# A change to a kernel

A Trainium2 kernel in raw Bass. Each change is traced through the code before it is run; then its result is given, and at the end why.

## The inputs

From the reference program:

~~~python
D_MODEL = 2048
BATCH = 1
SEQ = 256
DEPTH = 1
CHUNK = 64
D_MIX = D_MODEL
NORM_EPS = 1e-6
DSA_WIDTH = D_MIX // 2
DSA_HEAD_DIM = 128
DSA_HEADS = DSA_WIDTH // DSA_HEAD_DIM
IDX_HEADS = 16
IDX_DIM = 64
TOPK_MAX = 256
ROPE_THETA = 10000.0
RWKV_WIDTH = D_MIX - DSA_WIDTH
RWKV_HEAD_DIM = 64
RWKV_HEADS = RWKV_WIDTH // RWKV_HEAD_DIM
DECAY_LORA = 64
AICL_LORA = 64
GATE_LORA = 160
GN_EPS = 64e-5
N_GROUPS = 4
EXPERTS_PER_GROUP = 4
N_EXPERTS = N_GROUPS * EXPERTS_PER_GROUP
TOP_K_IN_GROUP = 2
D_EXPERT = 512
DSA_SPLITS = (DSA_WIDTH, DSA_WIDTH, DSA_WIDTH, IDX_HEADS * IDX_DIM, IDX_DIM, IDX_HEADS)
RWKV_SPLITS = (RWKV_WIDTH, DECAY_LORA, RWKV_WIDTH, RWKV_WIDTH, AICL_LORA, GATE_LORA)
DSA_COLS = sum(DSA_SPLITS)
RWKV_COLS = sum(RWKV_SPLITS)
IN_COLS = DSA_COLS + RWKV_COLS
A_HEADS = 8
A_EXPAND = 128
A_HEAD_V = 128
A_WIDTH = A_HEADS * A_EXPAND
A_CHUNK = 16
B_GROUPS = ((128, 1), (512, 4), (2048, 16))
B_HEADS_PER_GROUP = 4
B_HEAD_DIM = 64
C_WIDTH = 768
def setup_inputs(seed=0):
    out = dict(first_inputs(seed))
    for name, value in second_inputs(seed + 1).items():
        if name != "x":
            out[name + "_2"] = value
    return out
def setup_inputs(seed=0):
    import zlib
    import numpy as np
    out = dict(_drawn_inputs(seed))
    spreads = {}
    factors = {'q_gain': 7.277,
     'k_gain': 8.0,
     'k_k': 22.336,
     'k_a': 3.0,
     'ln_x_w': 6.824,
     'ln_x_b': 26.91,
     'b_route_group': 8.0,
     'b_route_expert': 29.315,
     'rel_bias_2': 49.662,
     'mix_norm_pre_2': 5.194,
     'mix_norm_post_2': 86.251,
     'b_gate_2': 37.926,
     'hgrn_norm_w_2': 53.989,
     'conv_b_2': 64.0,
     'conv_ln_g_2': 200.0,
     'conv_ln_b_2': 200.0,
     'mlp_norm_pre_2': 21.656,
     'mlp_norm_post_2': 88.651,
     'g_ffn': 4.797}
    for name, (base, spread) in spreads.items():
        noise = np.random.default_rng([zlib.crc32(name.encode()), seed]).standard_normal(out[name].shape)
        drawn = base * np.exp(spread * noise) if base else spread * noise
        out[name] = __import__('jax').numpy.asarray(drawn.astype(out[name].dtype))
    for name, factor in factors.items():
        out[name] = (out[name] * factor).astype(out[name].dtype)
    return out
~~~

## The kernel

This version passes the check below. Parts that the changes do not touch are left out, as marked.

~~~python
from contextlib import ExitStack
import numpy as np
import concourse.bass as bass
from concourse import mybir
F32 = mybir.dt.float32
F32R = mybir.dt.float32r
U32 = mybir.dt.uint32
ALU = mybir.AluOpType
ACT = mybir.ActivationFunctionType
AX = mybir.AxisListType
P = 128
D = 2048
S = 256
T = S // P
KT = D // P
RING = 8
FEW = 4
KC = 4
NB = 512
HD, NH = 128, 8
IH, ID = 16, 64
AW = NH * HD
# ... lines 23 to 30 left out
NG, EPG = 4, 4
NE = NG * EPG
FE = 512
SLICES = 16
GH, GK = 8, 128
GW = GH * GK
BH, BD = 12, 64
# ... lines 38 to 40 left out
CT = CW // P
# ... lines 42 to 76 left out
    half = width // 2
    inv = np.float32(10000.0) ** (-np.arange(half, dtype=np.float32) * np.float32(2.0 / width))
    ang = (np.arange(S, dtype=np.float32)[:, None] * inv[None, :]).astype(np.float32)
    both = np.stack([np.cos(ang.astype(np.float64)), np.sin(ang.astype(np.float64))])
# ... lines 81 to 111 left out
        self.engine, self.sem, self.n = engine, sem, 0
# ... lines 113 to 126 left out
    def load(self, sp, slot, src, k, cols=NB, view=None):
# ... lines 128 to 130 left out
    def first(self, sp, src, slots=RING, begin=0, view=None):
# ... lines 132 to 135 left out
    def rest(self, sp, src, iters, body, slots=RING):
        per, base = body // slots, [n - 1 for n in self.loads]
# ... lines 138 to 147 left out
    def done(self, engine, j, i, body, slots=RING):
        engine.wait_ge(self.free[j % slots], i * (body // slots) + (self.uses[j % slots] + j // slots + 2))
    def used(self, iters, body, slots=RING):
# ... lines 151 to 154 left out
    def __init__(self, stage, ring, act, body, ready=None, slots=RING, width=NB, view=None):
        self.view = ring.buf if view is None else view
        self.ring, self.act, self.body, self.nc = ring, act, body, stage.chip.nc
        self.ready, self.slots = ready is not None, slots
        self.w = [stage.sb(f"w_{n}", [P, 4, self.HALF, width], F32R) for n in ("hi", "lo")]
        self.a = ready if self.ready else [stage.sb(f"a_{n}", [P, KT, S], F32R) for n in ("hi", "lo")]
        self.hi_done, self.lo_done, self.half_used, self.act_hi, self.act_lo = (
            stage.sem(n) for n in ("hi_done", "lo_done", "half_used", "act_hi", "act_lo"))
    def parts(self, k, t):
        tt = slice(t * P, (t + 1) * P)
        return self.a[0][:, k, tt], self.a[1][:, k, tt]
    def begin_scalar(self, sc, cols=lambda j: NB):
# ... lines 167 to 171 left out
    def begin_vector(self, ve, cols=lambda j: NB):
# ... lines 173 to 189 left out
    def chunks(self, make, engine, i, first, last, cols=lambda j: NB):
# ... lines 191 to 196 left out
    def done(self, engine, j, i=0):
        self.ring.done(engine, j, i, self.body, self.slots)
    def half_done(self, engine, j):
        engine.wait_ge(self.half_used, j + 3)
    def hi_half(self, sc, j, half, i, cols=NB):
        ring, slot = self.ring, j % self.slots
# ... lines 203 to 210 left out
    def hi(self, sc, j, i, cols=NB):
        for half in range(2):
            self.hi_half(sc, j, half, i, cols)
    def lo_half(self, ve, j, half, i, cols=NB):
# ... lines 215 to 218 left out
    def lo(self, ve, j, i, cols=NB):
        for half in range(2):
            self.lo_half(ve, j, half, i, cols)
    def use_half(self, pe, j, half, out, parts, k0, first, last, cols=NB, tiles=T, i=0):
# ... lines 223 to 233 left out
    def use(self, pe, j, i, out, parts, k0, first, last, cols=NB, tiles=T):
        if not self.ready:
            pe.wait_ge(self.act_lo, k0 // KC + 1)
        for half in range(2):
            self.use_half(pe, j, half, out, parts, k0, first and half == 0, last and half == 1, cols, tiles, i)
# ... lines 239 to 255 left out
class Chip:
    def __init__(self, nc, ctx, dram):
# ... lines 258 to 260 left out
        self.ring = Ring(nc, lambda n: ctx.enter_context(nc.semaphore(n)),
                         ctx.enter_context(nc.sbuf_tensor("ring", [P, RING, KC, NB], F32)))
        self.cols = ctx.enter_context(nc.sbuf_tensor("cols", [P, P], F32))
        self.warm = ctx.enter_context(nc.sbuf_tensor("warm", [P, 1], F32))
    def c(self, name):
        at, n = COL[name]
# ... lines 267 to 280 left out
    def sb(self, name, shape, dt=F32):
        return self.ctx.enter_context(self.chip.nc.sbuf_tensor(f"{self.name}_{name}", shape, dt))
    def sem(self, name):
        self.sems.append(self.chip.nc.alloc_semaphore(f"{self.name}_{name}"))
        return self.sems[-1]
    def steps(self, engine, name):
        return Steps(engine, self.sem(name))
CC = {}
# ... lines 289 to 295 left out
    nc, ring, d = chip.nc, chip.ring, chip.dram
    with Stage(chip, "par") as st:
        rows = st.sb("rows", [P, P])
# ... lines 299 to 334 left out
    def __init__(self, chip, st, x, y, sums, out, gain, shift=None):
        self.chip, self.x, self.y, self.sums, self.out, self.gain, self.shift = chip, x, y, sums, out, gain, shift
# ... lines 337 to 345 left out
        nc, step = self.chip.nc, Steps(ve, self.dve)
# ... lines 347 to 350 left out
        at = slice(q * NB, (q + 1) * NB)
# ... lines 352 to 395 left out
class Modulation:
# ... lines 397 to 401 left out
        at = CC["c_2"][0]
        self.c = lambda k: chip.cols[:, at + k:at + k + 1].broadcast_to([P, 32])
        self.bank = lambda part: chip.psum[:, 7]
# ... lines 405 to 442 left out
        ring = self.chip.ring
# ... lines 444 to 446 left out
        ring, n = self.chip.ring, (upto - self.start) // RING
        ring.loads, ring.uses = [x + n - 1 for x in self.loads], [x + n for x in self.uses]
# ... lines 449 to 452 left out
    def use(self, pe, n):
        ring, nc = self.chip.ring, self.chip.nc
        for j in range(self.used, self.used + n):
            part, k = divmod(j, KT)
            if k == 0 and part:
                pe.wait_ge(self.copied, part)
            pe.wait_ge(ring.full[j % RING], 16 * (self.uses[j % RING] + (j - self.start) // RING + 1))
            self.product(pe, j, ring.buf[:, j % RING]).then_inc(ring.free[j % RING], 1)
        self.used += n
# ... lines 462 to 467 left out
    def leave(self, sc):
        last = self.left * KT + KT - 1
# ... lines 470 to 482 left out
def rwkv(chip, mixT, x1, vt, bonus, ada):
    nc, d, bank = chip.nc, chip.dram, chip.psum
# ... lines 485 to 492 left out
    half = lambda i: slice(H * i, H * i + H)
    heads = lambda a: a.rearrange("p t (h c) -> p t h c", h=RH)
    with Stage(chip, "rw") as st:
# ... lines 496 to 510 left out
        rows = pool_[:, 7168:7168 + 3 * AW].rearrange("p (j n) -> p j n", j=3)
        gup, gup2 = vt[:, 0:AW], vt[0:LG - P, AW:2 * AW]
        low = pool_[:, 10240:10240 + 4 * S].rearrange("p (j s) -> p j s", j=4)
# ... lines 514 to 540 left out
        at = lambda r0, a, n: d["proj1"][r0:r0 + S, DSA_COLS + a:DSA_COLS + a + n].rearrange("(t p) n -> p t n", p=P)
        mu_of = lambda a, n: row(d["rwkv_shift_mix"][:, a:a + n])
        with nc.Block() as block:
            @block.sync
            def _(sp):
# ... lines 546 to 556 left out
                sp.dma_start(rows[:, 0], row(d["k_k"])).then_inc(rows_in, 16)
                sp.dma_start(rows[:, 1], row(d["k_a"])).then_inc(rows_in, 16)
# ... lines 559 to 563 left out
                sp.dma_start(rows[:, 2], row(d["r_k"].rearrange("a h c -> a (h c)"))).then_inc(rk_in, 16)
# ... lines 565 to 569 left out
            def _(po):
                step = Steps(po, pool_dve)
                nc.gpsimd.memset(low[LW:LW + 1, 0:2], 1.0).then_inc(ones_in, 1)
# ... lines 573 to 583 left out
            def _(ve):
# ... lines 585 to 638 left out
                wide = lambda n, m: over(over(mask(n), 1, m), 1, 2)
                for f in range(8):
# ... lines 641 to 650 left out
                    nc.vector.tensor_tensor(to, src[:, :, :, H:], wide("rw_upto", 4), ALU.mult).then_inc(masked, 1)
                ve.wait_ge(n_set, 1)
                for t in range(T):
                    ve.wait_ge(prod, 9 + t)
                    src = bank[:, t * 2:t * 2 + 2].rearrange("p h (q n) -> p h q n", q=Q)
                    nc.vector.copy_predicated(five(N_)[:, t], wide("inv0", Q).bitcast(U32), src).then_inc(masked, 1)
# ... lines 657 to 682 left out
            def _(sc):
# ... lines 684 to 687 left out
                for j, n in enumerate((LW, LA, P, LG - P)):
                    nc.scalar.copy(low[0:n, j], bank[0:n, j, 0:S]).then_inc(small, 1)
# ... lines 690 to 707 left out
                for dst, sign in ((fall, -1.0), (grow[:], 1.0)):
                    for t in range(T):
                        ins = nc.scalar.activation(two(dst)[:, t], c4[:, t], ACT.Exp, scale=sign)
                    ins.then_inc(act, 1)
# ... lines 712 to 720 left out
                for i in range(FILLS):
                    sc.wait_ge(xs, i + 1)
                    nc.scalar.copy(quarter(X, i % QUARTERS), bank[:, i % 2]).then_inc(xs_left, 1)
                sc.wait_ge(ys, FILLS)
                for g in range(QUARTERS):
                    sc.wait_ge(av, g + 1)
                    nc.scalar.copy(quarter(Av, g), bank[:, g]).then_inc(av_left, 1)
                for g in range(QUARTERS):
                    sc.wait_ge(ga, g + 1)
                    nc.scalar.copy(quarter(Ga, g), bank[:, 4 + g]).then_inc(ga_left, 1)
# ... lines 731 to 937 left out
ORDER_OUT = [(0, 0), (0, 1), (1, 0), (1, 1), (0, 2), (0, 3), (1, 2), (1, 3)] + [(b, c) for b in (2, 3) for c in range(KC)]
def mix_output(chip, mixT, x1, vt, bonus, ada, weights, next_weights):
    nc, d, ring, bank = chip.nc, chip.dram, chip.ring, chip.psum
    body, turns_at, spare = len(ORDER_OUT), 3, 8
# ... lines 942 to 946 left out
    last = lambda b: max(j for j, at in enumerate(ORDER_OUT) if at[0] == b)
    spare_slot = lambda n: FEW + n % FEW
    ada.end(72)
    with Stage(chip, "wout") as st:
        split = Split(st, ring, mixT, body, slots=FEW)
# ... lines 952 to 956 left out
        with nc.Block() as block:
# ... lines 958 to 1003 left out
            def _(sc):
                hi = lambda first, end: split.chunks(split.hi, sc, 0, first, end)
# ... lines 1006 to 1025 left out
            def _(ve):
# ... lines 1027 to 1034 left out
                nc.vector.tensor_tensor(heads(y), heads(y), over(stat[:], 3, RN), ALU.subtract).then_inc(centred, 1)
# ... lines 1036 to 1060 left out
                for j in range(5, body + 2):
                    if j < body:
                        lo(j, j + 1)
                    if j - 2 in [last(b) for b in range(D // NB)]:
                        if j - 2 == last(0):
                            ve.wait_ge(x_in, 16)
                        leave(ORDER_OUT[j - 2][0])
        ring.used(1, body, FEW)
        for s in range(FEW, RING):
            ring.uses[s] += spare // FEW
# ... lines 1071 to 1076 stand in the diff
        self.w, self.b = st.sb("w", [P, KT, NG + NE]), st.sb("b", [P, NG + NE])
        self.masks = st.sb("masks", [P, NCONST - RT0])
        self.w_in, self.b_in, self.masks_in = (st.sem(n) for n in ("w_in", "b_in", "masks_in"))
    def load(self, sp):
# ... lines 1081 to 1086 left out
def normed_parts(chip, name, x, y, parts, gain, ada, inputs):
    nc, bank = chip.nc, chip.psum
    with Stage(chip, name) as st:
        mean, scale, tmp = st.sb("mean", [P, T]), st.sb("scale", [P, T]), st.sb("tmp", [P, T])
        summed, dve, asked, rooted, scaled, turned, hi_made, lo_made = (
            st.sem(n) for n in ("summed", "dve", "asked", "rooted", "scaled", "turned", "hi_made", "lo_made"))
        groups = KT // 2
        src = lambda k: bank[:, k // 2 % 4, k % 2 * S:(k % 2 + 1) * S]
        with nc.Block() as block:
# ... lines 1096 to 1100 left out
            def _(sc):
# ... lines 1102 to 1104 left out
                for g in range(groups):
                    sc.wait_ge(turned, g + 1)
                    for k in (2 * g, 2 * g + 1):
                        ins = nc.scalar.activation(parts[0][:, k], src(k), ACT.Identity, scale=gain[:, k:k + 1])
                    ins.then_inc(hi_made, 1)
            @block.vector
            def _(ve):
# ... lines 1112 to 1117 left out
                for g in range(groups):
                    ve.wait_ge(hi_made, g + 1)
                    for k in (2 * g, 2 * g + 1):
                        ins = nc.vector.scalar_tensor_tensor(parts[1][:, k], src(k), gain[:, k:k + 1],
                                                             parts[0][:, k].bitcast(F32), ALU.mult, ALU.subtract)
                    ins.then_inc(lo_made, 1)
            @block.tensor
            def _(pe):
                ada.use(pe, 8)
                pe.wait_ge(scaled, T)
                for g in range(groups):
                    if g >= 4:
                        pe.wait_ge(lo_made, g - 3)
# ... lines 1131 to 1133 left out
                                                 chip.c("ident"))
                    mm.then_inc(turned, 1)
class Routing:
# ... lines 1137 to 1143 stand in the diff
    n_up, one, last = 8, 12, len(ROUNDS) - 1
    group = [sp.value_load(rt.order[0:1, r:r + 1], min_val=0, max_val=NG - 1) for r in range(NG)]
    def chunk(i, j):
        s, q = divmod(j - n_up, one)
        if s < 0:
            s, q = 0, j
        elif s < last and q < n_up:
            s = s + 1
        else:
            q = q if s == last else q - n_up
            return source(2, group[ROUNDS[s][0]] * EPG + ROUNDS[s][1], q)
        return source(q // KC, group[ROUNDS[s][0]] * EPG + ROUNDS[s][1], q % KC)
    return chunk
def route(chip, y, rt, back, gain, ada, inputs, source):
    nc, d, bank = chip.nc, chip.dram, chip.psum
    N = NG + NE
    with Stage(chip, "route") as st:
        w, b, masks, w_in, b_in, masks_in = inputs.w, inputs.b, inputs.masks, inputs.w_in, inputs.b_in, inputs.masks_in
        w_parts = [st.sb(f"w_{n}", [P, KT, N], F32R) for n in ("hi", "lo")]
# ... lines 1163 to 1169 left out
        size, rank, of = st.sb("size", [P, NG]), st.sb("rank", [P, NG]), st.sb("of", [P, NG, NG])
# ... lines 1171 to 1174 left out
        y_hi, y_lo = (st.sb(f"y_{n}", [P, T, D], F32R) for n in ("hi", "lo"))
# ... lines 1176 to 1185 left out
        gather = lambda k: bank[:, spare[k % 4], 0:SLOTS]
        with nc.Block() as block:
# ... lines 1188 to 1192 left out
            def _(pe):
# ... lines 1194 to 1217 left out
                def gather_in(k):
                    if k >= 4:
                        pe.wait_ge(lo_made, k - 3)
# ... lines 1221 to 1236 left out
                for r in range(1, NG):
                    for t in range(T):
                        mm = nc.tensor.matmul(bank[0:CAP[r], 1, r * EPG:(r + 1) * EPG], exact[:, t, block_of(r)],
                                              ep[:, t], start=(t == 0), stop=(t == T - 1))
                mm.then_inc(backs, 1)
                for k in range(8, KT):
                    gather_in(k)
            @block.scalar
            def _(sc):
                sc.wait_ge(w_in, 32)
                nc.scalar.copy(w_parts[0][:], w[:]).then_inc(w_hi, 1)
                for t in range(T):
                    nc.scalar.copy(y_hi[:, t], y[:, t]).then_inc(y_cast, 1)
                sc.wait_ge(gone, 1)
                nc.scalar.activation(gp[:], gp[:], ACT.Exp).then_inc(exps, 1)
                sc.wait_ge(gone, 2)
                nc.scalar.activation(ep[:], ep[:], ACT.Exp).then_inc(exps, 1)
# ... lines 1254 to 1260 stand in the diff
                step = Steps(ve, dve)
                ve.wait_ge(w_hi, 1)
                nc.vector.tensor_tensor(w_parts[1][:], w[:], w_parts[0][:].bitcast(F32), ALU.subtract).then_inc(w_lo, 1)
                for t in range(T):
                    ve.wait_ge(y_cast, t + 1)
                    nc.vector.tensor_tensor(y_lo[:, t], y[:, t], y_hi[:, t].bitcast(F32), ALU.subtract).then_inc(y_left, 1)
# ... lines 1267 to 1274 left out
                step(nc.vector.tensor_tensor(gp[:], g, over(gmax[:], 2, NG), ALU.subtract))
# ... lines 1276 to 1312 left out
                for t in range(T):
                    for r in range(1, NG):
                        step(nc.vector.tensor_scalar(slots[:, t, block_of(r)], slot[:, 0:CAP[r]], where[:, t, r:r + 1],
# ... lines 1316 to 1331 left out
                step(nc.vector.tensor_tensor(share[:], share[:], gsum[:], ALU.mult))
                step(nc.vector.tensor_tensor(ep[:], ep[:], over(share[:], 2, EPG), ALU.mult))
                ve.sem_inc(weighed, 1)
                step(nc.vector.tensor_scalar(mine[:], mine[:], 1.0, None, ALU.is_equal))
# ... lines 1336 to 1351 stand in the diff
    last = len(ROUNDS) - 1
    body = len(ROUNDS) * one
    base = lambda s: n_up + s * one
# ... lines 1355 to 1360 stand in the diff
        split = Split(st, ring, None, body, ready=rt.parts)
        heT = [st.sb(f"heT_{n}", [P, KC, S], F32R) for n in ("hi", "lo")]
        n_mod = 6 * KT
        mod_rows, mod_bias = (mod[0:n_mod, n * P:(n + 1) * P] for n in range(2))
        mod_in, mod_dve, mod_turned, mod_made, squared = (
# ... lines 1366 to 1377 stand in the diff
            @block.sync
            def _(sp):
                chunk = expert_chunk(sp, rt, source)
# ... lines 1381 to 1383 left out
                ring.rest(sp, chunk, 1, body)
                ring.first(sp, next_weights, FEW)
            @block.tensor
# ... lines 1387 to 1393 stand in the diff
                def down(s, j0, ended=None, behind=None):
                    pe.wait_ge(heT_lo, s + 1)
                    for b in range(4):
                        if behind is not None and b == (1 if rank(s) == 0 else 2):
                            pe.wait_ge(returned, 4 * rank(behind))
                        if b == 1 and s:
# ... lines 1400 to 1406 stand in the diff
                def turn_he(s):
                    n = rows(s)
                    pe.wait_ge(he_done, s + 1)
                    for k in range(KC):
                        for t in range(tiles(s)):
                            at = (k % 2 * T + t if rank(s) == 0 else k) * P
                            mm = nc.tensor.transpose(bank[:, 4 + (k // 2 if rank(s) == 0 else 0), at:at + n],
# ... lines 1414 to 1420 stand in the diff
                    if b > 1:
                        pe.wait_ge(returned, 4 * (r - 1) + b - 1)
                    for t in range(T):
                        mm = nc.tensor.matmul(bank[:, low_bank + b % 2 * 2 + t], back[0:n, r - 1, t * P:(t + 1) * P],
# ... lines 1425 to 1431 left out
                for s in range(last):
                    ended = s - 1 if s and ends(s - 1) else None
                    up(s + 1, base(s), ended)
                    if ended is not None:
                        pe.wait_ge(returned, 4 * rank(ended) - 1)
                    if s == 0:
                        pe.wait_ge(mod_made, 1)
                    down(s, base(s) + n_up, behind=ended)
                    pe.wait_ge(added, 4 * s + (3 if rank(s) == 0 else tiles(s + 1)))
                    turn_he(s + 1)
                down(last, base(last), last - 1)
            @block.scalar
            def _(sc):
                hi = lambda j0, first, end: split.chunks(split.hi, sc, 0, j0 + first, j0 + end)
# ... lines 1446 to 1452 stand in the diff
                        for k in range(2):
                            ins = nc.scalar.copy(heT[0][:, 2 * k:2 * k + 2], flat(k))
                    else:
                        ins = nc.scalar.copy(heT[0][:, :, 0:rows(s)], one_tile[:, :, 0:rows(s)])
                    ins.then_inc(heT_hi, 1)
                hi(0, 0, 6)
                f(0, 3)
                hi(0, 6, n_up + 2)
                for s in range(last):
# ... lines 1462 to 1468 stand in the diff
                for b in range(4):
                    sc.wait_ge(returned, 4 * (rank(last - 1) - 1) + b + 1)
                    for t in range(T):
                        if b:
                            sc.wait_ge(squared, T * (b - 1) + t + 1)
                        nc.scalar.activation(he[:, t], x1[:, t, b * NB:(b + 1) * NB], ACT.Square,
                                             accum_out=squares[:, t, b:b + 1]).then_inc(squared, 1)
# ... lines 1476 to 1483 stand in the diff
                        ins = nc.vector.scalar_tensor_tensor(he[0:n, t], he[0:n, t], share, bank[0:n, 2 + t],
                                                             ALU.mult, ALU.mult)
                    ins.then_inc(he_done, 1)
                def turned_lo(s):
                    ve.wait_ge(heT_hi, s + 1)
                    if rank(s) == 0:
                        for k in range(2):
                            ks = slice(2 * k, 2 * k + 2)
# ... lines 1492 to 1504 stand in the diff
                        ins = nc.vector.tensor_copy(sums[0:n, cols], bank[0:n, low(s, b)])
                    else:
                        ve.wait_ge(added, 4 * s)
                        ins = nc.vector.tensor_tensor(sums[0:n, cols], sums[0:n, cols], bank[0:n, low(s, b)], ALU.add)
                    ins.then_inc(added, 1)
                def give_back(s, b, low_bank):
                    cols, at = slice(b * NB, (b + 1) * NB), low_bank + b % 2 * 2
                    ve.wait_ge(placed, 4 * (rank(s) - 1) + b + 1)
                    if low_bank == 0:
                        ve.wait_ge(added, 4 * last + b + 1)
                    nc.vector.tensor_tensor(x1[:, :, cols], x1[:, :, cols], bank[:, at:at + 2], ALU.add).then_inc(returned, 1)
                lo(0, 0, n_up)
# ... lines 1517 to 1519 left out
                lo(0, n_up, n_up + 2)
# ... lines 1521 to 1524 left out
                for part, name in ((1, "mix_norm_pre_2"), (4, "mlp_norm_pre_2")):
                    g, c0 = modc[:, part * KT:(part + 1) * KT], CC[name][0]
                    step(nc.vector.scalar_tensor_tensor(g, g, 1.0, chip.cols[:, c0:c0 + KT], ALU.add, ALU.mult))
                for s in range(last):
                    turned_lo(s)
                    for b in range(4):
# ... lines 1531 to 1536 stand in the diff
                        add(s, b, base(s) + n_up + b)
                turned_lo(last)
                for b in range(4):
                    if b < 2:
                        lo(base(last), 2 + b, 3 + b)
                    add(last, b, base(last) + b)
                    give_back(last - 1, b, 0)
        ring.used(1, body)
def feed_forward(chip, act, out, weights, per, x, squares0, gain, shift, part, post):
    nc, ring, bank, d = chip.nc, chip.ring, chip.psum, chip.dram
# ... lines 1547 to 1549 left out
    n_up = 4
    one = n_up + KC
    body, last = one * per, SLICES - 1
    rounds, left = divmod(last, per)
    pair = lambda b: 4 if b % 2 == 0 else 6
    base = lambda e: n_up + e * one
    at = lambda i, e, step, first: i * (per * step) + (e * step + first)
    with Stage(chip, "mlp") as st:
        split = Split(st, ring, act, body)
# ... lines 1559 to 1564 left out
        act_, he = st.sb("act", [P, T, FE]), st.sb("he", [P, T, FE])
        heT = [st.sb(f"heT_{n}", [P, KC, S], F32R) for n in ("hi", "lo")]
        act_done, he_done, turned, heT_hi, heT_lo, added = (
            st.sem(n) for n in ("act_done", "he_done", "turned", "heT_hi", "heT_lo", "added"))
# ... lines 1569 to 1572 left out
        he_parts = lambda k, t: tuple(x[:, k, t * P:(t + 1) * P] for x in heT)
# ... lines 1574 to 1580 left out
        with nc.Block() as block:
            @block.sync
            def _(sp):
                ring.first(sp, weights, RING, FEW)
                sp.wait_ge(split.act_lo, KT // KC)
# ... lines 1586 to 1596 left out
            def _(pe):
# ... lines 1598 to 1607 left out
                def turn_he(i, e):
                    pe.wait_ge(he_done, at(i, e, 1, 3))
# ... lines 1610 to 1615 left out
                def step(i, e):
                    up(i, base(e))
                    down(i, e, base(e) + n_up)
                    pe.wait_ge(added, at(i, e, 4, 4))
                    turn_he(i, e)
# ... lines 1621 to 1627 left out
            def _(sc):
                hi = lambda i, j0, first, end: split.chunks(split.hi, sc, i, j0 + first, j0 + end)
                def f(i, e, j):
                    ring.done(sc, j, i, body)
                    sc.wait_ge(he_done, at(i, e, 1, 2))
                    nc.scalar.activation(act_[:], bank[:, 0:2], ACT.Relu).then_inc(act_done, 1)
                def turned_hi(i, e):
                    sc.wait_ge(turned, at(i, e, 1, 1))
                    for k in range(2):
                        ins = nc.scalar.copy(heT[0][:, 2 * k:2 * k + 2], bank[:, 4 + k].rearrange("p (k s) -> p k s", k=2))
                    ins.then_inc(heT_hi, 1)
                def step(i, e):
                    turned_hi(i, e)
                    hi(i, base(e), 2, 6)
                    f(i, e, base(e) + 3)
                    hi(i, base(e), 6, one + 2)
# ... lines 1644 to 1670 left out
            def _(ve):
                lo = lambda i, j0, first, end: split.chunks(split.lo, ve, i, j0 + first, j0 + end)
                def f(i, e):
                    ve.wait_ge(act_done, at(i, e, 1, 2))
                    nc.vector.tensor_tensor(he[:], act_[:], act_[:], ALU.mult).then_inc(he_done, 1)
                def turned_lo(i, e):
                    ve.wait_ge(heT_hi, at(i, e, 1, 1))
                    for k in range(2):
                        ks = slice(2 * k, 2 * k + 2)
                        ins = nc.vector.tensor_tensor(heT[1][:, ks], bank[:, 4 + k].rearrange("p (k s) -> p k s", k=2),
                                                      heT[0][:, ks].bitcast(F32), ALU.subtract)
                    ins.then_inc(heT_lo, 1)
# ... lines 1683 to 1688 left out
                def step(i, e):
                    turned_lo(i, e)
                    lo(i, base(e), 2, n_up + 2)
                    f(i, e)
                    for b in range(4):
                        lo(i, base(e), n_up + 2 + b, n_up + 3 + b)
                        add(i, e, b, base(e) + n_up + b)
                ve.sem_inc(he_done, 1)
# ... lines 1697 to 1723 left out
                for b in range(4):
# ... lines 1725 to 1728 left out
                    if b:
                        done = slice((b - 1) * NB, b * NB)
# ... lines 1731 to 1751 left out
        self.now, self.parts = 0, [[part, next(part)] for part in parts]
# ... lines 1753 to 1771 left out
class BiasRows:
    def __init__(self, chip, st, rooms):
# ... lines 1774 to 1778 left out
        self.tab_in, self.dve, self.wide, self.made, self.vecs, self.stored = (
            st.sem(n) for n in ("tab_in", "tab_dve", "wide", "bias_made", "vecs", "rows_out"))
# ... lines 1781 to 1789 left out
    def tensor(self, pe):
        yield 4
        pe.wait_ge(self.wide, 1)
# ... lines 1793 to 1798 left out
    def vector(self, ve):
        nc, step = self.chip.nc, Steps(ve, self.dve)
# ... lines 1801 to 1805 left out
        ve.sem_inc(self.wide, 1)
# ... lines 1807 to 1810 left out
class Convolution:
# ... lines 1812 to 1836 left out
        for x, at in ((self.a, self.C0), (self.g, self.C0 + CW)):
            sp.dma_start(x, d["proj2"][:, at:at + CW].rearrange("(t p) n -> p t n", p=P)).then_inc(self.ag_in, 16)
    def tensor(self, pe, bias):
        chip, nc, bank = self.chip, self.chip.nc, self.chip.psum
# ... lines 1841 to 1859 left out
    def scalar(self, sc):
        nc, bank = self.chip.nc, self.chip.psum
# ... lines 1862 to 1864 left out
        for c in range(CT // 2):
            yield self.start + 8 + c
            sc.wait_ge(self.turned, c + 2)
            nc.scalar.copy(self.uT[:, 2 * c:2 * c + 2, self.PAD:], tiled(bank[:, 4 + c], S)).then_inc(self.left, 1)
# ... lines 1869 to 1875 left out
    def vector(self, ve):
        nc, bank, acc, step = self.chip.nc, self.chip.psum, self.acc, Steps(ve, self.dve)
# ... lines 1878 to 1884 left out
        n, done = step.n, CT // 2
        for j in range(CK):
            for half in range(2):
                yield self.start + self.TAPS + 2 * j + half
                if j == 0:
                    ve.wait_ge(self.left, done)
                else:
                    ve.wait_ge(self.dve, n - 1)
                for c in range(half * done, half * done + done):
                    x, w = self.uT[:, c, j:j + S], self.tapT[:, c, j:j + 1]
                    if j == 0:
                        ins = nc.vector.tensor_scalar(acc[:, c], x, w, self.col("conv_b_2")[:, c:c + 1], ALU.mult, ALU.add)
                    else:
                        ins = nc.vector.scalar_tensor_tensor(acc[:, c], x, w, acc[:, c], ALU.mult, ALU.add)
                ins.then_inc(self.dve, 1)
                n += 1
        yield self.end
        step.n = n
# ... lines 1903 to 1918 left out
class Recurrence:
    LEVELS, FIRST, EACH = 8, 24, 4
    TURNS = (3, 3, 4, 5, 6, 7, 7, 8)
    def __init__(self, chip, st, rooms, yT, start, stored):
        self.chip, self.yT, self.start, self.stored = chip, yT, start, stored
        heads = lambda a: tiled(a, S)
        wide = lambda a: tiled(a, GW)
# ... lines 1926 to 1931 left out
        self.at, self.at01 = tiled(rooms.flat(2 * W, GH * T * P), P), tiled(rooms.slot(0, 0, GH * P), P)
# ... lines 1933 to 1946 left out
        self.after = start + self.FIRST + self.EACH * self.LEVELS
# ... lines 1948 to 1969 left out
    def tensor(self, pe, conv):
        nc, bank = self.chip.nc, self.chip.psum
        for g, (src, _) in enumerate(self.turns):
# ... lines 1973 to 2007 left out
        for g in range(GH // 2):
            yield self.after + 13 + g // 2
            pe.wait_ge(self.done, 1)
            turn(nc, pe, bank[:, 4 + g], self.chip.c("ident"),
                 [self.o[:, t, k * P:(k + 1) * P] for k in (2 * g, 2 * g + 1) for t in range(T)], self.turned2)
    def scalar(self, sc):
        nc, bank, step = self.chip.nc, self.chip.psum, Steps(sc, self.act)
# ... lines 2015 to 2022 left out
        for g, (_, dst) in enumerate(self.turns):
            yield self.start + self.TURNS[g] + 1
            sc.wait_ge(self.turned, g + 1)
            nc.scalar.copy(dst, tiled(bank[:, 4 + g % 3], S)).then_inc(self.left, 1)
        yield self.start + 10
        sc.wait_ge(self.left, len(self.turns))
        step(nc.scalar.activation(self.kT, self.z, ACT.Sigmoid, scale=-1.0))
# ... lines 2030 to 2032 left out
        step(nc.scalar.activation(self.qh, self.qh, ACT.Exp, scale=-1.0))
        yield self.start + 13
        sc.wait_ge(self.asked_e, 2)
        step(nc.scalar.activation(self.la, self.la, ACT.Ln, scale=2.0 ** 50))
        step(nc.scalar.activation(self.l1, self.l1, ACT.Ln))
        step(nc.scalar.activation(self.qh, self.qh, ACT.Ln, bias=1.0))
# ... lines 2039 to 2043 left out
        step(nc.scalar.activation(self.suf, self.suf, ACT.Exp, scale=-1.0))
        yield self.start + 19
        step(nc.scalar.activation(self.suf, self.suf, ACT.Ln, bias=1.0))
# ... lines 2047 to 2059 left out
        for g in range(GH // 2):
            yield self.after + 14 + g // 2
            sc.wait_ge(self.turned2, g + 1)
            nc.scalar.copy(self.yT[:, 2 * g:2 * g + 2], tiled(bank[:, 4 + g], S)).then_inc(self.left2, 1)
    def vector(self, ve):
        nc, bank, step = self.chip.nc, self.chip.psum, Steps(ve, self.dve)
        at_, n = CC["hgrn_lb_logits_2"]
        logits = self.chip.cols[:, at_:at_ + n]
        e, lb, la, l1, kT, pre, suf, qh, kh, at = (self.e, self.lb, self.la, self.l1, self.kT, self.pre, self.suf, self.qh,
                                                   self.kh, self.at)
# ... lines 2070 to 2113 left out
        for lvl in range(self.LEVELS):
# ... lines 2115 to 2123 left out
            if lvl < self.LEVELS - 1:
# ... lines 2125 to 2127 left out
                lo, hi = self.halves(suf, lvl)[0], self.halves(pre, lvl)[1]
# ... lines 2129 to 2157 left out
class DilatedAttention:
# ... lines 2159 to 2179 left out
    def sync(self, sp, hg):
        d, rows = self.chip.dram, self.chip.dram["bias_rows"]
# ... lines 2182 to 2193 left out
        chip, nc, bank, n3 = self.chip, self.chip.nc, self.chip.psum, len(GROUPS)
# ... lines 2195 to 2197 left out
        for g, (src, _) in enumerate(self.turns):
# ... lines 2199 to 2243 left out
        nc, bank, n3 = self.chip.nc, self.chip.psum, len(GROUPS)
# ... lines 2245 to 2269 left out
        nc, bank, n3, step = self.chip.nc, self.chip.psum, len(GROUPS), Steps(ve, self.dve)
# ... lines 2271 to 2297 left out
        self.at = slice(part * D, (part + 1) * D)
        self.merged = yT[:].rearrange("p (t k) s -> p t (k s)", t=T)
        one = T * NB
        self.gate = [[tiled(rooms.slot(0, (3 * n + b) * one, one), NB) for b in range(3)] for n in range(2)]
        self.row, self.bias, self.weight = (rooms.slot(0, at, D) for at in (6 * one, 0, 3 * one))
        self.parts = [st.sb(f"m_{n}", [P, KT, S], F32R) for n in ("hi", "lo")]
# ... lines 2304 to 2309 left out
    def wide(self, bank):
        return tiled(bank, S)
# ... lines 2312 to 2315 left out
    nc, ring, d, bank = chip.nc, chip.ring, chip.dram, chip.psum
# ... lines 2317 to 3084 left out
def declare(nc, arrays):
# ... lines 3086 to 3089 left out
    d["proj2"] = nc.dram_tensor("proj2", (S, IN2), F32, kind="Internal").ap()
    d["bias_rows"] = nc.dram_tensor("bias_rows", (BH, P, BVEC), F32, kind="Internal").ap()
# ... lines 3092 to 3109 left out
~~~

## The check

Each version is built for the chip and then run in the instruction-level simulator with its race detector on. The run must end, and the outputs must be finite and agree with the reference within bounds. A version can fail by a data race, a semaphore race, a deadlock, NaN or inf, wrong values, a read of memory that it has not written, or a refusal by the build. The simulator fills memory that was never written with NaN and refuses most reads of bytes that still belong to an earlier tile.

## Change 1, to the kernel above

~~~diff
--- before.py
+++ after.py
@@ -1071,6 +1071,8 @@
         ada.used += spare
 CAP, AT = (0, P, 86, 64), (0, 0, P, P + 86)
 SLOTS = AT[3] + CAP[3]
+BOTH = 3
+LOW = (0, SLOTS + CAP[3], SLOTS + CAP[3] + P, SLOTS)
 class RouteInputs:
     def __init__(self, chip, st):
         self.d = chip.dram
@@ -1137,7 +1139,7 @@
     def __init__(self, ctx, nc):
         sb = lambda n, s, dt=F32: ctx.enter_context(nc.sbuf_tensor(f"rt_{n}", s, dt))
         self.parts = [sb(f"a_{n}", [P, KT, S], F32R) for n in ("hi", "lo")]
-        self.slot_parts = [sb(f"s_{n}", [P, KT, SLOTS], F32R) for n in ("hi", "lo")]
+        self.slot_parts = sb("s", [P, KT, T * SLOTS], F32R)
         self.order = sb("order", [P, NG], mybir.dt.int32)
         self.share, self.slot_share = sb("share", [P, T, EPG]), sb("slot_share", [P, NG, EPG])
 def expert_chunk(sp, rt, source):
@@ -1254,7 +1256,7 @@
                 ada.leave(sc)
                 for k in range(KT):
                     sc.wait_ge(gathered, k + 1)
-                    nc.scalar.activation(rt.slot_parts[0][:, k], gather(k), ACT.Identity,
+                    nc.scalar.activation(rt.slot_parts[:, k, 0:SLOTS], gather(k), ACT.Identity,
                                          scale=gain[:, k:k + 1]).then_inc(hi_made, 1)
             @block.vector
             def _(ve):
@@ -1336,16 +1338,21 @@
                 step(nc.vector.tensor_tensor(rt.share[:], ep[:], over(mine[:], 2, EPG), ALU.mult))
                 for k in range(KT):
                     ve.wait_ge(hi_made, k + 1)
-                    nc.vector.scalar_tensor_tensor(rt.slot_parts[1][:, k], gather(k), gain[:, k:k + 1],
-                                                   rt.slot_parts[0][:, k].bitcast(F32), ALU.mult,
-                                                   ALU.subtract).then_inc(lo_made, 1)
+                    for src in (slice(AT[BOTH], SLOTS), slice(0, AT[BOTH])):
+                        at = slice(LOW[BOTH], LOW[1]) if src.start else slice(LOW[1], T * SLOTS)
+                        ins = nc.vector.scalar_tensor_tensor(rt.slot_parts[:, k, at], gather(k)[:, src], gain[:, k:k + 1],
+                                                             rt.slot_parts[:, k, src].bitcast(F32), ALU.mult,
+                                                             ALU.subtract)
+                    ins.then_inc(lo_made, 1)
                 ve.wait_ge(backs, 2)
                 for r in range(1, NG):
                     n, at = CAP[r], (r - 1) * S
                     step(nc.vector.tensor_copy(back[0:n, r - 1], bank[0:n, 3 + at // 512, at % 512:at % 512 + S]))
                     step(nc.vector.tensor_copy(rt.slot_share[0:n, r], bank[0:n, 1, r * EPG:(r + 1) * EPG]))
-ROUNDS = ((1, 0), (1, 1), (1, 2), (0, 0), (1, 3), (2, 0), (2, 1), (0, 1),
-          (2, 2), (2, 3), (3, 0), (0, 2), (3, 1), (3, 2), (3, 3), (0, 3))
+                n, at = CAP[BOTH], (BOTH - 1) * S
+                step(nc.vector.tensor_copy(back[n:2 * n, BOTH - 1], bank[0:n, 3 + at // 512, at % 512:at % 512 + S]))
+ROUNDS = ((1, 0), (1, 1), (1, 2), (1, 3), (0, 0), (2, 0), (2, 1), (2, 2),
+          (2, 3), (0, 1), (3, 0), (3, 1), (0, 2), (3, 2), (3, 3), (0, 3))
 def experts(chip, x1, rt, back, he, sums, ada, mod, modc, squares, source, next_weights):
     nc, ring, bank, d = chip.nc, chip.ring, chip.psum, chip.dram
     n_up, one = 8, 12
@@ -1355,6 +1362,9 @@
     rank = lambda s: ROUNDS[s][0]
     tiles = lambda s: T if rank(s) == 0 else 1
     rows = lambda s: P if rank(s) == 0 else CAP[rank(s)]
+    both = lambda s: rank(s) == BOTH
+    wide = lambda s: T * rows(s) if both(s) else rows(s)
+    half = CAP[BOTH]
     low = lambda s, b: (4 if b % 2 == 0 else 6) if rank(s) == 0 else 4 + b
     ends = lambda s: rank(s) > 0 and ROUNDS[s][1] == EPG - 1
     with Stage(chip, "moe") as st:
@@ -1366,12 +1376,18 @@
             st.sem(n) for n in ("mod_in", "mod_dve", "mod_turned", "mod_made", "squared"))
         act_done, he_done, turned, heT_hi, heT_lo, added, placed, returned = (
             st.sem(n) for n in ("act_done", "he_done", "turned", "heT_hi", "heT_lo", "added", "placed", "returned"))
+        below, gated, upped = (st.sem(n) for n in ("below", "gated", "upped"))
         def parts(s):
             if rank(s) == 0:
                 return split.parts
-            at = slice(AT[rank(s)], AT[rank(s)] + rows(s))
-            return lambda k, t: (rt.slot_parts[0][:, k, at], rt.slot_parts[1][:, k, at])
-        he_parts = lambda s: lambda k, t: tuple(x[:, k, t * P:t * P + rows(s)] for x in heT)
+            at, low_at = (slice(x[rank(s)], x[rank(s)] + wide(s)) for x in (AT, LOW))
+            if both(s):
+                return lambda k, t: (rt.slot_parts[:, k, at], None)
+            return lambda k, t: (rt.slot_parts[:, k, at], rt.slot_parts[:, k, low_at])
+        def he_parts(s):
+            if both(s):
+                return lambda k, t: (heT[0][:, k, 0:wide(s)], None)
+            return lambda k, t: tuple(x[:, k, t * P:t * P + rows(s)] for x in heT)
         flat = lambda k: bank[:, 4 + k].rearrange("p (k s) -> p k s", k=2)
         one_tile = bank[:, 4].rearrange("p (k s) -> p k s", k=KC)
         with nc.Block() as block:
@@ -1387,7 +1403,7 @@
             def _(pe):
                 def up(s, j0, ended=None):
                     for j in range(n_up):
-                        split.use(pe, j0 + j, 0, lambda t, j=j: bank[0:rows(s), 2 * (j // KC) + t], parts(s),
+                        split.use(pe, j0 + j, 0, lambda t, j=j: bank[0:wide(s), 2 * (j // KC) + t], parts(s),
                                   j % KC * KC, j % KC == 0, j % KC == KC - 1, tiles=tiles(s))
                         if ended is not None and j % 2:
                             give_back(ended, j // 2, 4)
@@ -1400,7 +1416,7 @@
                             pe.wait_ge(added, 4 * s)
                         if b > 1 and rank(s) == 0:
                             pe.wait_ge(added, 4 * s + b - 1)
-                        split.use(pe, j0 + b, 0, lambda t, b=b: bank[0:rows(s), low(s, b) + t], he_parts(s), 0, True, True,
+                        split.use(pe, j0 + b, 0, lambda t, b=b: bank[0:wide(s), low(s, b) + t], he_parts(s), 0, True, True,
                                   tiles=tiles(s))
                         if ended is not None:
                             give_back(ended, b, 0)
@@ -1414,7 +1430,7 @@
                                                      he[0:n, t, k * P:(k + 1) * P], chip.c("ident")[0:n, 0:n])
                     mm.then_inc(turned, 1)
                 def give_back(s, b, low_bank):
-                    r, n = rank(s), rows(s)
+                    r, n = rank(s), wide(s)
                     if b == 0:
                         pe.wait_ge(added, 4 * s + 4)
                         pe.wait_ge(heT_lo, s + 2)
@@ -1446,7 +1462,16 @@
                 def f(s, j):
                     n = rows(s)
                     ring.done(sc, j, 0, body)
+                    if both(s):
+                        nc.scalar.copy(he[0:half, 1], bank[half:2 * half, 0]).then_inc(below, 1)
+                        return
                     nc.scalar.activation(he[0:n, 0:tiles(s)], bank[0:n, 0:tiles(s)], ACT.Silu).then_inc(act_done, 1)
+                def gated_silu(s):
+                    sc.wait_ge(gated, ROUNDS[s][1] + 1)
+                    nc.scalar.activation(he[0:half, 0], he[0:half, 0], ACT.Silu).then_inc(act_done, 1)
+                def below_up(s, j):
+                    ring.done(sc, j, 0, body)
+                    nc.scalar.copy(he[0:half, 1], bank[half:2 * half, 2]).then_inc(below, 1)
                 def turned_hi(s):
                     sc.wait_ge(turned, s + 1)
                     if rank(s) == 0:
@@ -1462,7 +1487,14 @@
                     turned_hi(s)
                     hi(base(s), 2, 6)
                     f(s + 1, base(s) + 3)
-                    hi(base(s), 6, one + 2)
+                    if both(s + 1):
+                        hi(base(s), 6, 7)
+                        gated_silu(s + 1)
+                        hi(base(s), 7, n_up + 2)
+                        below_up(s + 1, base(s) + n_up - 1)
+                        hi(base(s), n_up + 2, one + 2)
+                    else:
+                        hi(base(s), 6, one + 2)
                 turned_hi(last)
                 hi(base(last), 2, KC)
                 chip.warm_root()
@@ -1476,8 +1508,20 @@
             @block.vector
             def _(ve):
                 lo = lambda j0, first, end: split.chunks(split.lo, ve, 0, j0 + first, j0 + end)
+                def gate_sum(s):
+                    e = ROUNDS[s][1]
+                    ve.wait_ge(below, 2 * e + 1)
+                    nc.vector.tensor_tensor(he[0:half, 0], he[0:half, 1], bank[0:half, 0], ALU.add).then_inc(gated, 1)
                 def f(s):
                     r, e, n = *ROUNDS[s], rows(s)
+                    if both(s):
+                        ve.wait_ge(below, 2 * e + 2)
+                        nc.vector.tensor_tensor(he[0:n, 1], he[0:n, 1], bank[0:n, 2], ALU.add).then_inc(upped, 1)
+                        ve.wait_ge(upped, e + 1)
+                        ve.wait_ge(act_done, s + 1)
+                        nc.vector.scalar_tensor_tensor(he[0:n, 0], he[0:n, 0], rt.slot_share[0:n, r, e:e + 1], he[0:n, 1],
+                                                       ALU.mult, ALU.mult).then_inc(he_done, 1)
+                        return
                     ve.wait_ge(act_done, s + 1)
                     for t in range(tiles(s)):
                         share = rt.share[:, t, e:e + 1] if r == 0 else rt.slot_share[0:n, r, e:e + 1]
@@ -1492,13 +1536,16 @@
                             ins = nc.vector.tensor_tensor(heT[1][:, ks], flat(k), heT[0][:, ks].bitcast(F32), ALU.subtract)
                     else:
                         n = rows(s)
-                        ins = nc.vector.tensor_tensor(heT[1][:, :, 0:n], one_tile[:, :, 0:n],
-                                                      heT[0][:, :, 0:n].bitcast(F32), ALU.subtract)
+                        lower = heT[0][:, :, n:2 * n] if both(s) else heT[1][:, :, 0:n]
+                        ins = nc.vector.tensor_tensor(lower, one_tile[:, :, 0:n], heT[0][:, :, 0:n].bitcast(F32),
+                                                      ALU.subtract)
                     ins.then_inc(heT_lo, 1)
                 def add(s, b, j):
-                    n, cols = rows(s), slice(b * NB, (b + 1) * NB)
+                    n, cols = wide(s), slice(b * NB, (b + 1) * NB)
                     ring.done(ve, j, 0, body)
                     if rank(s) == 0:
+                        if s and ends(s - 1):
+                            ve.wait_ge(returned, 4 * (rank(s - 1) - 1) + b + 1)
                         ins = nc.vector.tensor_tensor(x1[:, :, cols], x1[:, :, cols], bank[:, low(s, b):low(s, b) + 2],
                                                       ALU.add)
                     elif ROUNDS[s][1] == 0:
@@ -1531,6 +1578,8 @@
                         lo(base(s), 2 + 2 * b, 4 + 2 * b)
                         if s and ends(s - 1):
                             give_back(s - 1, b, 4)
+                        if b == 1 and both(s + 1):
+                            gate_sum(s + 1)
                     f(s + 1)
                     for b in range(4):
                         lo(base(s), n_up + 2 + b, n_up + 3 + b)
~~~

### Trace

1. The hunks, in diff order.
 - Constants: adds `BOTH = 3` and `LOW`.
 - Routing: `slot_parts` becomes one tensor of `T * SLOTS` columns.
 - `route`, scalar: the hi copy goes to columns `0:SLOTS`.
 - `route`, vector: the lo subtraction is split in two instructions; `back` gets a second copy at partitions 64 to 127; `ROUNDS` is reordered.
 - `experts` helpers: `both`, `wide`, `half`; semaphores `below`, `gated`, `upped`; `parts` and `he_parts` return `None` as low part for rank 3.
 - PE: `up`, `down` and `give_back` use `wide(s)` rows.
 - - Scalar: `f`, `gated_silu`, `below_up`, and a split of the `hi` chunks for rank 3, in the same order.
 - Vector: `gate_sum`, a branch in `f`, `turned_lo` into `heT[0]`, `wide` rows in `add`, a `returned` wait in the rank 0 branch of `add`, and a call of `gate_sum`.

2. Layout. `CAP = (0, 128, 86, 64)` and `AT = (0, 0, 128, 214)`, so `SLOTS = 278` and `T * SLOTS = 556`. `LOW = (0, 342, 470, 278)`. For rank 3, `AT` gives 214:342, which is hi 214:278 followed by lo 278:342. Rank 1 low is 342:470 and rank 2 low is 470:556. The tensor has the bytes of the two old ones, 2 x 278 columns per k, so space does not grow.

3. Are all 556 columns written before use? Scalar writes 0:278. On the vector engine, `src = 214:278` gives `at = 278:342`, 64 wide; `src = 0:214` has start 0, so `at = 342:556`, 214 wide. The widths match. `ve.wait_ge(hi_made, k + 1)` precedes both reads, and `lo_made` sits on the second instruction. The Trainium skill describes the ScalarE and VectorE queues as strict FIFO, and the two write disjoint columns. Each reads one PSUM input and SBUF operands, within the limit of one PSUM tensor input. Every column is covered.

4. Is `back[64:128, 2]` written? The added `tensor_copy` reads `bank[0:64]` and writes partitions 64 to 127, and the loop writes 0 to 63. A PE `give_back` with n = 128 therefore finds full rows. `add` writes `sums[0:128]` at expert 0 of rank 3 and accumulates afterwards. Both halves return through the same slot matrix, which is the sum hi plus lo.

5. What does `use_half` do with a low part of `None`? Its body is left out, so this cannot be settled from the print.

6. The rank 3 hand-off, first at s + 1 = 10, expert 0. Scalar `f` copies `bank[64:128, 0]` to `he[0:64, 1]`, `below` = 1. `gate_sum` waits 1, writes `he[0:64, 0]`, `gated` = 1. `gated_silu` waits 1, increments `act_done`. `below_up` overwrites `he[0:64, 1]`; could it beat the read in `gate_sum`? No: scalar has already passed the `gated` wait. `below` = 2, then `f` waits `2 * e + 2` = 2, `upped` = 1, `act_done` = s + 1 = 11, one increment per round. Expert 3 gives `below` 7 and 8, `gated` 4. The values agree. Both engines read bank 0 in turn, and bank 2 likewise, ordered by `below`.

7. Could that hand-off overwrite `he` while PE is still transposing the previous round? Scalar runs `turned_hi(s)`, with `sc.wait_ge(turned, s + 1)`, before `f(s + 1, ...)`; the vector engine waits `heT_hi` before `gate_sum`. Both stand behind the transposes.

8. `turned_lo` for rank 3 writes `heT[0][:, :, 64:128]` after `heT_hi`, while scalar wrote 0:64. `he_parts` reads 0:128 of it. The columns exist, since heT has S = 256.

9. The new order of rounds: 0 to 3 are (1,0) to (1,3); 4 is (0,0); 5 to 8 are rank 2; 9 is (0,1); 10 and 11 are (3,0), (3,1); 12 is (0,2); 13 and 14 are (3,2), (3,3); 15 is (0,3). `ends(s)` holds at 3, 8 and 14, so each is followed by a rank 0 round: 4, 9 and 15.

10. PE at s = 4, ended = 3. `up(5)` writes banks 0 and 2, while `give_back(3, b, 4)` writes banks 4, 5 or 6, 7 after `added` 16 and `heT_lo` 5. Then PE waits `returned` 3, so banks 4 and 5 are free for `down(4)` b = 0. At b = 1 the condition for rank 0 waits `returned` 4, so 6 and 7 are free. No bank is overwritten early.

11. The x1 accesses at s = 4 on the vector engine: `give_back(3, b, 4)` runs for b = 0 to 3 in the first loop, bringing `returned` to 1 to 4. Then `add(4, b)` waits `4 * (1 - 1) + b + 1`, that is 1 to 4. All four increments come from earlier instructions on the queue. At s = 9, `returned` goes 5 to 8 first, and `add(9, b)` waits 5 to 8. Both trips pass, and the new wait orders two updates of x1.

12. The third trip where the wait applies is s = 15. `rank(15)` is 0, `s` is nonzero, and `ends(14)` is true, as (3,3) has rank 3 and expert 3 = `EPG - 1`. So `add(last, 0, ...)` issues `ve.wait_ge(returned, 4 * (3 - 1) + 0 + 1)`, a wait for 9.

13. Who brings `returned` to 9? The only printed increment is in vector `give_back`, `.then_inc(returned, 1)`. Ranks 1 and 2 have given 8. Is round 14 given back in the loop? The loop is `for s in range(last)`, s up to 14, and calls `give_back(s - 1, b, 4)` where `ends(s - 1)`; s = 15 is outside it. Round 14 is given back only in the tail:
 `add(last, b, base(last) + b)` and then `give_back(last - 1, b, 0)`.
So the ninth increment stands after the wait, on the same engine. The vector stream cannot reach it.

14. Could another engine supply it? PE and scalar only wait on `returned` in the printed lines: PE through `placed` feeds the vector `give_back`, and scalar waits `4 * (rank(last - 1) - 1) + b + 1` = 9 for its Square. The existing `give_back` itself waits `added >= 4 * last + b + 1` = 61 for low bank 0, which confirms that the tail wants add before give-back. The new wait demands the reverse: `added` 61 needs `returned` 9, and `returned` 9 needs `added` 61. That is a closed cycle, independent of timing.

15. Weighing. The layout, the rank 3 hand-off, the moved give-backs at rounds 4 and 9 and their banks hold. The unseen `use_half` leaves a small chance that the build stops earlier on `None`. The certain fault on the printed lines is the vector engine waiting in `add(15, 0)` for a `returned` that only its own later instruction makes. The forecast is a deadlock in the last round of the experts, with scalar stuck on 9 as well.

Verdict before the run: it deadlocks (chance of passing: 3 in 100).

### Result

The version deadlocked.

~~~text
DeadlockException: Deadlock detected!
simulate(): machine quiescent with 10 timeline(s) still parked — deadlock:
  Core 0: DVE waits for an instruction of its own.
  The program has branches, so an instruction said to be still to come may never run.
  Core 0: DVE is stuck at I-15570 (TensorTensor, kernel.py:1549): moe_returned (Sem143) is 8 and must be >= 9. DVE I-15573 (TensorTensor, kernel.py:1562) would add 1, but comes 2 instructions after this wait, on the same engine; 3 more instructions would add to it.
  Core 0: PL is stuck at I-15609 (EventSemaphore, just before kernel.py:278): barrier_Pool_Activation_PE_DVE_SP_gather (Sem96) is 1 and must be >= 4. SP I-22937 (Drain, just before kernel.py:130) would add 1, but comes 210 instructions after I-15607, where SP is stuck; 10 more instructions would add to it.
  Core 0: ACT is stuck at I-14502 (Activation, kernel.py:1506): moe_returned (Sem143) is 8 and must be >= 9. DVE I-15573 (TensorTensor, kernel.py:1562) would add 1, but comes 2 instructions after I-15570, where DVE is stuck; 3 more instructions would add to it.
  Core 0: SP is stuck at I-15607 (EventSemaphore, just before kernel.py:1833): barrier_Pool_Activation_PE_DVE_SP_release (Sem97) is 0 and must be >= 1. PL I-15610 (EventSemaphore, ju
~~~

## Trying a fix

Steps 12 to 14 found this fault. DVE stands at `moe_returned` 8, needing 9, in `add(15, 0)`; its own `give_back(14, 0, 0)`, two instructions later, adds it. The repair must exempt `s = last`, where `give_back` already orders the `x1` updates through `added`.

~~~diff
--- before.py
+++ after.py
@@ -1545,5 +1545,5 @@
                     ring.done(ve, j, 0, body)
                     if rank(s) == 0:
-                        if s and ends(s - 1):
+                        if 0 < s < last and ends(s - 1):
                             ve.wait_ge(returned, 4 * (rank(s - 1) - 1) + b + 1)
                         ins = nc.vector.tensor_tensor(x1[:, :, cols], x1[:, :, cols], bank[:, low(s, b):low(s, b) + 2],
~~~

Rounds 4 and 9 keep their wait. In round 15 `add` raises `added` to 61, the tail's `give_back` passes its wait for 61 and raises `returned` to 9, which frees scalar. The two `x1` updates of each column block stay ordered by `added`. No count changes. The remaining risk is a race or a wrong value in the tail or the final comparison, which the deadlock hid; the rank 3 rounds have already run to their end. Chance of passing: 88 in 100.

The patched version passed the check.

The run confirms that the last round completes and the outputs agree; the patched version was not run on a chip. The patch cures the fault: it removes only the wait that could not be met, keeps those of rounds 4 and 9, and gives up nothing of the change. The forecast's "the rank 3 rounds have already run to their end" leaves out their give-back, which first ran to its end in this run.

## Why change 1 failed

The rule that decides: an increment behind a wait in the same in-order queue cannot satisfy that wait. The Trainium skill calls the VectorE queue strict FIFO and lists unsatisfiable waits as a cause of hangs, so a chip would hang too (not run).

Before the change the rank 0 branch of `add` had no wait on `returned`, so the tail could call `add` first and `give_back` after it.

The trace in hindsight. The trace reached the real cause; the deciding steps 12 to 14 hold.

Step 5 rested on left-out lines, the body of `use_half`. The first run got past the build and reached round 15, so a `None` low part did not stop the build, and the patched version passes with it.

To carry over. When a wait is added to a helper, find for each of its calls, one in a loop's tail included, which instruction makes the awaited increment and whether it stands later on the same engine.
